# A change to a kernel

A Trainium2 kernel in Tile. Each change is traced through the code before it is run; then its result is given, and at the end why.

## The inputs

From the reference program:

~~~python
D_MODEL = 1024
BATCH = 1
SEQ = 256
DEPTH = 2
DEC_BATCH = 1
DEC_SEQ = 512
PAST_LEN = 128
N_META = 16
BLOCK = 128
WINDOW = 128
ROPE_THETA = 500000.0
MLA_HEADS = D_MODEL // 64
MLA_NOPE = 64
MLA_ROPE = 32
MLA_V = 64
MLA_KV_RANK = 4 * MLA_NOPE
MLA_Q_RANK = 3 * MLA_KV_RANK
GQA_Q_HEADS = 16
GQA_KV_HEADS = 4
GQA_GROUP = GQA_Q_HEADS // GQA_KV_HEADS
GQA_HEAD_DIM = D_MODEL // GQA_Q_HEADS
GQA_ROT = GQA_HEAD_DIM // 4
D_FF = 4 * D_MODEL
N_MLA_LAYERS = (DEPTH + 1) // 2
N_GQA_LAYERS = DEPTH // 2
DN_ALPHA = (2.0 * DEPTH) ** 0.25
DN_BETA = (8.0 * DEPTH) ** -0.25
LN_EPS = 1e-5
RMS_EPS = 1e-6
NEG_INF = -1e30
kernel_name = 'hybrid_mla_swa_sink_encoder'
_drawn_inputs = setup_inputs
def setup_inputs(seed: int = 0) -> dict:
    key = jax.random.key(seed)
    ks = jax.random.split(key, 20)
    def nrm(k, shape, scale):
        return jax.random.normal(k, shape, jnp.float32) * scale
    d = D_MODEL
    a, g = N_MLA_LAYERS, N_GQA_LAYERS
    qkv_out = (GQA_Q_HEADS + 2 * GQA_KV_HEADS) * GQA_HEAD_DIM
    return {
        'x_prompt': nrm(ks[0], (BATCH, SEQ, d), 1.0),
        'x_sample': nrm(ks[1], (DEC_BATCH, DEC_SEQ, d), 1.0),
        'meta_tokens': nrm(ks[2], (N_META, d), 1.0),
        'mla_w_in': nrm(ks[3], (a, d, MLA_Q_RANK + MLA_KV_RANK + MLA_ROPE), d ** -0.5),
        'mla_g_q': 1.0 + nrm(ks[4], (a, MLA_Q_RANK), 0.02),
        'mla_w_uq': nrm(ks[5], (a, MLA_Q_RANK, MLA_HEADS * (MLA_NOPE + MLA_ROPE)), MLA_Q_RANK ** -0.5),
        'mla_g_kv': 1.0 + nrm(ks[6], (a, MLA_KV_RANK), 0.02),
        'mla_w_ukv': nrm(ks[7], (a, MLA_KV_RANK, MLA_HEADS * (MLA_NOPE + MLA_V)), MLA_KV_RANK ** -0.5),
        'mla_w_o': nrm(ks[8], (a, MLA_HEADS * MLA_V, d), DN_BETA * (MLA_HEADS * MLA_V) ** -0.5),
        'gqa_w_qkv': nrm(ks[9], (g, d, qkv_out), d ** -0.5),
        'gqa_sink': nrm(ks[10], (g, GQA_Q_HEADS), 0.5),
        'gqa_w_o': nrm(ks[11], (g, GQA_Q_HEADS * GQA_HEAD_DIM, d), DN_BETA * (GQA_Q_HEADS * GQA_HEAD_DIM) ** -0.5),
        'mlp_w1': nrm(ks[12], (DEPTH, d, D_FF), d ** -0.5),
        'mlp_w2': nrm(ks[13], (DEPTH, D_FF, d), DN_BETA * D_FF ** -0.5),
        'ln1_g': 1.0 + nrm(ks[14], (DEPTH, d), 0.02),
        'ln1_b': nrm(ks[15], (DEPTH, d), 0.02),
        'ln2_g': 1.0 + nrm(ks[16], (DEPTH, d), 0.02),
        'ln2_b': nrm(ks[17], (DEPTH, d), 0.02),
    }
def setup_inputs(seed=0):
    import zlib
    import numpy as np
    out = dict(_drawn_inputs(seed))
    spreads = {}
    factors = {'meta_tokens': 3.944, 'mla_g_q': 8.0, 'mla_g_kv': 8.0, 'gqa_sink': 22.857}
    for name, (base, spread) in spreads.items():
        noise = np.random.default_rng([zlib.crc32(name.encode()), seed]).standard_normal(out[name].shape)
        drawn = base * np.exp(spread * noise) if base else spread * noise
        out[name] = __import__('jax').numpy.asarray(drawn.astype(out[name].dtype))
    for name, factor in factors.items():
        out[name] = (out[name] * factor).astype(out[name].dtype)
    return out
~~~

## The kernel

This version passes the check below. Parts that the changes do not touch are left out, as marked.

~~~python
import math
from contextlib import ExitStack, nullcontext
import numpy as np
import concourse.bass as bass
import concourse.tile as tile
from concourse import mybir
from concourse._compat import with_exitstack
from concourse.masks import make_identity
F32 = mybir.dt.float32
F32R = mybir.dt.float32r
AF = mybir.ActivationFunctionType
ALU = mybir.AluOpType
# ... lines 13 to 17 left out
META = 16
HALF = 400
# ... lines 20 to 25 left out
BLOCKS = [
# ... lines 27 to 32 left out
]
MASK_OFF = [0, 272, 544, 816, 1216, 1616]
MASK_W = 1888
QCH = [[(0, 92), (92, 90), (182, 90)], [(0, 106), (106, 106), (212, 106), (318, 106), (424, 104)]]
UNITS = [[(0, 1, 2)], [(0, 1, 2), (3, 4)]]
IN_ORDER = [6, 7, 8, 0, 1, 2, 3, 4, 5]
# ... lines 39 to 45 stand in the diff
POOL_SQUARES = (2, 5)
POOL_SUMS = 6
SCALE_AHEAD = 3
ATT_PRIORITY, LN_PRIORITY = 30, 300
UP_FIRST = (3, 0, 1, 2)
UPN = len(UP_FIRST)
LAST = 28
GROUPS = [(j, j + 2) for j in range(UPN, LAST, 4)]
TURNS = {1: (0, 0), 2: (0, 1), 3: (1, 0), 5: (1, 1)}
DOWN_ORDERS = ((7, 1, 6, 5, 3, 4, 2), (1, 7, 6, 5, 3, 2, 4))
class Held:
    def __init__(self, tag, make, t=None):
# ... lines 58 to 63 stand in the diff
        self.busy = {}
        self.turns = {tag: [] for tag in bufs}
    def stage(self, tag, make):
        h = Held(tag, make)
        self.bufs[tag] = 1
        self.given[tag], self.turns[tag] = [], [h]
        h.after = set()
        return h
    def held(self, tag, make=None, t=None):
        h = Held(tag, make, t)
        if t is not None:
            self.given[tag].append(h)
        return h
    def task(self, engine, cost, run, reads=(), writes=(), new=(), port=False, ends=()):
        n, deps, held = len(self.tasks), set(), {}
        for x in (*reads, *writes):
            while isinstance(x, tuple):
                x = x[0]
            if isinstance(x, Held):
                held[id(x)] = x
        for h in new:
            self.turns[h.tag].append(h)
        for x in reads:
            w, r = self.last.setdefault(x, [[], []])
            deps.update(w)
            r.append(n)
        for x in writes:
            w, r = self.last.setdefault(x, [[], []])
            deps.update(r or w)
            self.last[x] = [[n], []]
        for h in held.values():
            h.left += 1
            deps.update(h.after)
        for h in ends:
            h.after.add(n)
        self.tasks.append((engine, cost, run, deps - {n}, list(held.values()), port or engine == "POOL"))
    def lag(self, i, k):
        a = self.tasks[i][0]
        return 0 if a == self.tasks[k][0] == "PE" else self.LAG[a]
    def forward(self, deps, after, late):
        tasks, n = self.tasks, len(self.tasks)
        line = [i for i in range(n) if tasks[i][0] == "PE"]
        done, begin, places = {}, {}, []
# ... lines 107 to 111 left out
        at = {id(h): h.t for v in self.given.values() for h in v}
        left = {}
        def start(i):
            e, held, port = tasks[i][0], tasks[i][4], tasks[i][5]
            t = max(ready[i], free[e], free["PORT"] if port else 0.0)
            for h in held:
# ... lines 118 to 123 left out
        while ready:
            starts = sorted((t, late[i], i) for i, t in ((i, start(i)) for i in ready) if t is not None)
            assert starts, "no task can be issued"
            t, _, i = starts[0]
            e, cost, _, _, _, port = tasks[i]
# ... lines 129 to 137 left out
            e, cost, _, _, held, port = tasks[i]
# ... lines 139 to 143 left out
            if port:
                free["PORT"] = t + cost
            for h in held:
                if id(h) not in at:
                    turns[h.tag].remove(h)
                    _, at[id(h)], before = slots[h.tag].pop(0)
                    if before is not None:
                        places.append((before, i))
                left[id(h)] = left.get(id(h), h.left) - 1
                if left[id(h)] == 0:
                    slots[h.tag].append((t + cost + self.LAG[e], at[id(h)], i))
                    slots[h.tag].sort(key=lambda s: s[0])
            for k in after[i]:
                wait[k] -= 1
                if wait[k] == 0:
                    ready[k] = max(done[d] + self.lag(d, k) for d in deps[k])
        assert len(begin) == n
        return begin, at, places
    def order(self, rounds=8):
        tasks, n = self.tasks, len(self.tasks)
        deps = [set(t[3]) for t in tasks]
        line = [i for i in range(n) if tasks[i][0] == "PE"]
        for a, b in zip(line, line[1:]):
            deps[b].add(a)
        after = [[] for _ in range(n)]
        for i in range(n):
            for d in deps[i]:
                after[d].append(i)
        users = {}
        for i, t in enumerate(tasks):
            for h in t[4]:
                users.setdefault(id(h), []).append(i)
        turns = [[] for _ in range(n)]
        for tag, b in self.bufs.items():
            all_ = self.given[tag] + self.turns[tag]
            for x, y in zip(all_, all_[b:]):
                k = users[id(y)][0]
                for i in users[id(x)]:
                    if i < k:
                        turns[i].append(k)
        late = [0.0] * n
        for i in reversed(range(n)):
            late[i] = min([late[k] - self.lag(i, k) for k in after[i] + turns[i]], default=0.0) - tasks[i][1]
        first = min(late)
        late = [x - first for x in late]
        best = None
        for _ in range(rounds):
            begin, at, places = self.forward(deps, after, late)
            end = max(begin[i] + tasks[i][1] for i in begin if tasks[i][0] == "PE")
            if best is None or end < best[0]:
                best = (end, begin, at)
            more = [list(v) for v in after]
            for a, b in places:
                more[a].append(b)
            stop = dict.fromkeys((*self.LAG, "PORT"), end)
            late = [0.0] * n
            for i in sorted(range(n), key=lambda i: -begin[i]):
                e, cost, port = tasks[i][0], tasks[i][1], tasks[i][5]
                t = min([late[k] - self.lag(i, k) for k in more[i]], default=end)
                t = min(t, stop[e], stop["PORT"] if port else end) - cost
                late[i] = t
                stop[e] = t + (cost / 2 if e == "SP" else 0)
                if port:
# ... lines 207 to 217 stand in the diff
                        k = self.at[id(h)]
                        if isinstance(k, int) and (h.tag, k) not in tiles:
                            tiles[h.tag, k] = self.own[h.tag](k)
# ... lines 221 to 227 stand in the diff
        self.raw_bufs, self.ahead = raw_bufs, ahead
        self.places = {None: (pool, "wsp", split_bufs)}
        self.ready = {}
        self.next = 0
    def load(self, parts=1):
        nc = self.nc
        i = self.next
        key, src, n, where = self.specs[i]
# ... lines 236 to 240 left out
        def part(a, b):
            nc.sync.dma_start(raw[:, a:b], src[:, a:b])
            nc.scalar.copy(sp[:, 0, a:b], raw[:, a:b])
            nc.vector.tensor_tensor(sp[:, 1, a:b], raw[:, a:b], sp.bitcast(F32)[:, 0, a:b], ALU.subtract)
        self.parts = [lambda a=a: part(a, a + n // parts) for a in range(0, n, n // parts)]
        if parts == 1:
            self.parts.pop()()
        assert key not in self.ready, key
        self.ready[key] = (i, sp)
        self.next += 1
        return True
    def give(self, key, sp):
        assert self.specs[self.next][0] == key
        self.ready[key] = (self.next, sp)
        self.next += 1
    def get(self, key, ahead=None, keep=False):
        while key not in self.ready:
            assert self.load(), key
# ... lines 259 to 261 left out
        while self.next <= min(i + (self.ahead if ahead is None else ahead), len(self.specs) - 1):
# ... lines 263 to 265 left out
def merged(*parts):
    lists = [list(p) for p in parts]
    order = sorted((((i + 0.5) / len(l), k, i) for k, l in enumerate(lists) for i in range(len(l))))
    for _, k, i in order:
        lists[k][i]()
@with_exitstack
def tile_encoder(ctx: ExitStack, tc: tile.TileContext, ins: dict, y):
    nc = tc.nc
    V, S, G = nc.vector, nc.scalar, nc.gpsimd
    def pool(name, bufs=1, space=None, side=None, stack=ctx):
        kw = dict(name=name, bufs=bufs, reuse_waits="tile")
        if space is not None:
            kw["space"] = space
        if side is not None:
            kw["side"] = side
        return stack.enter_context(tc.tile_pool(**kw))
# ... lines 282 to 316 left out
    def use(key, src, n=1024, where=None):
# ... lines 318 to 325 left out
    for hf in range(2):
# ... lines 327 to 345 left out
    def after(a, b):
# ... lines 347 to 355 left out
    def rstd_bcast(tp, sums, n, count, eps, nm, marks=None):
# ... lines 357 to 359 left out
        for i in range(m):
            for j, v in enumerate(sums):
                last = nc.tensor.matmul(st[:w, i : i + 1], v[:, i * w : (i + 1) * w], ones, start=j == 0, stop=j == len(sums) - 1)
# ... lines 363 to 402 left out
    for _ in range(7):
# ... lines 404 to 407 left out
    cp = pool("cp", stack=att)
# ... lines 409 to 412 left out
    with ExitStack() as st:
# ... lines 414 to 418 left out
        for _ in range(3):
# ... lines 420 to 437 left out
        for o in IN_ORDER:
            w = W.get(("in", o))
            for h in range(2):
# ... lines 441 to 451 left out
                which, first = (0, o == 0) if o < 6 else (1, o == 6)
# ... lines 453 to 484 left out
    ROPE = (64, 0)
# ... lines 486 to 494 left out
    def krope(s):
        for ka, kb in ((272, 400), (400, 800)) if s == 1 else ((0, 272),):
            for e in range(2):
                rows = slice(ROPE[e], ROPE[e] + 32)
# ... lines 499 to 536 left out
    def qnope(s, p, a, b):
        c0, n = SEQ[s][1], b - a
        ps = ps_p(f"qn{s}{p}{a}")
        gemm(ps[:, :n], wq[p], 6, P, 0, cq, (c0 + a, c0 + b))
        for e in range(2):
            rows = slice(64 * e, 64 * e + 64)
# ... lines 543 to 545 left out
    def knope(s, p, a, b):
# ... lines 547 to 549 left out
        ps = ps_p(f"kn{s}{p}{a}")
        gemm(ps[:, :n], wkv[g], 2, 256, (p % 2) * P, ckv, (c0 + a, c0 + b))
        for e in range(2):
            rows = slice(64 * e, 64 * e + 64)
# ... lines 554 to 563 left out
        ps = ps_p(f"v{s}{g}{b0}")
# ... lines 565 to 572 left out
        ps = ps_p(f"vm{g}")
# ... lines 574 to 597 left out
    def soft_items(s, p, u, no, out):
# ... lines 599 to 603 left out
        def one(j, c, es):
# ... lines 605 to 613 left out
            for e in es:
                rows = slice(0, 96) if e == 0 else slice(0, P)
# ... lines 616 to 640 left out
    def av_items(s, p, u, no, Pt):
# ... lines 642 to 649 left out
        def tmain(j, e):
# ... lines 651 to 655 left out
            if s == 1:
                src = [Pt[2 * j + e][:qm, META + k * P : META + (k + 1) * P] for k in range(4)]
                dst = t["PT"][:, e, :, cols]
            else:
                src = [Pt[j][:qm, x, META + k * P : META + (k + 1) * P] for x in range(2) for k in range(2)]
# ... lines 661 to 675 left out
        def avs():
            vt, vm = V_[s, g], vmz[g % 2]
# ... lines 678 to 742 left out
        w, ps = eo[o]
# ... lines 744 to 747 left out
    last = [[lambda k=k: osplit(0, k) for k in ks] for ks in ((0,), (1, 2), (3, 4), (5, 6))]
# ... lines 749 to 751 left out
    first = [lambda: vchunk(0, 0, 0), lambda: vmeta(0), k_piece(0, 0, 0), query_scale]
# ... lines 753 to 803 left out
    for hf in range(2):
# ... lines 805 to 825 left out
    def mlp_middle(mp, sqp, late_sum, T, n, l, tiles, yt=None):
        plan = Plan(
            {"wsp": 3, "wraw": 3, "wx": 1, "w22": 1, "h2": 14, "sq": 6, "w": 8},
            {
                "h2": lambda k: h2_tile(mp, f"{l}_{k}", n),
                "sq": lambda k: sq_tile(sqp, f"{l}_{k}"),
                "w": lambda k: ps_w(f"w{l}_{k}"),
# ... lines 833 to 835 left out
        MM = 183 if n == HALF else 174
        ENGINE = {"DVE": V, "POOL": G}
        plan.busy = {"DVE": 1300.0, "ACT": 300.0, "POOL": 300.0}
        c0 = (0, 0) if l == 0 else (META, 0)
        def new(tag, make=None):
            return plan.held(tag, make)
        def weights(nm):
            return new("wsp", lambda: wp.tile([P, 2, 1024], F32R, tag="wsp", name=f"wsp{nm}", bufs=3))
        def raw(src, nm, tag="wraw"):
# ... lines 845 to 857 left out
        def add(out, a, b, op, engine, get, cost=None):
            def run():
                o, x, y = get()
                ENGINE[engine].tensor_tensor(o, x, y, op)
            plan.task(engine, cost, run, reads=[*a, *b], writes=out)
# ... lines 863 to 928 left out
        def layer_norm():
# ... lines 930 to 936 left out
            def mean():
                plan.task("PE", 690, lambda: nc.tensor.matmul(pm.t[:, :HALF], part, total.t, start=True, stop=True), reads=[total], writes=[pm], new=[pm])
                for o in range(8):
# ... lines 940 to 942 left out
                    if o > 1:
                        v = vs[o % 2]
                        on, cost = ("POOL", 852) if o in POOL_SQUARES else ("DVE", 570)
                        plan.task(on, cost, lambda on=on, v=v, d=d: ENGINE[on].tensor_tensor(v.t, v.t, d.t, ALU.add), reads=[v, d], writes=[v], port=True)
            def sums():
                def run():
                    for i in range(4):
                        for j, v in enumerate(vs):
                            nc.tensor.matmul(st.t[:100, i : i + 1], v.t[:, i * 100 : (i + 1) * 100], ones, start=j == 0, stop=j == 1)
# ... lines 952 to 955 left out
                def run():
                    for i in range(4):
                        nc.tensor.matmul(rb.t[:, i * 100 : (i + 1) * 100], rst[:100, i : i + 1].to_broadcast([100, P]), ident[:100, :100], start=True, stop=True)
# ... lines 959 to 976 left out
        def right_operands(k):
            b12, b22, b11, b21 = [(lambda hf=hf, o=o: acc[:, hf, o, c0[hf] : c0[hf] + n], ("acc", hf, o)) for hf in range(2) for o in (k, 4 + k)]
            def made(X, i, a, b, name, at):
# ... lines 980 to 992 left out
        def up_slab(j, hf, w, steps=(range(8),), between=None):
            ps, d = bank(f"uf{l}_{j}{hf}"), tmp(f"f{l}_{j}{hf}")
            for i, ks in enumerate(steps):
                def run(ks=ks):
                    for k in ks:
                        a = k * P
                        mm3(ps.t[:, :n], w.t[:, 0, a : a + P], w.t[:, 1, a : a + P], h[0][:, hf, k, :n], h[1][:, hf, k, :n], k == 0, k == 7)
# ... lines 1000 to 1011 left out
                    def run(ps=ps, a=a):
                        for o in range(4):
                            nc.tensor.transpose(ps.t[:, o * P : (o + 1) * P], acc[:, hf, 4 * q + o, a : a + P], ident)
# ... lines 1015 to 1025 left out
        def up_pair(j, operands, beside=None):
# ... lines 1027 to 1031 left out
                def run():
                    for k in range(4):
                        a = c.start + k * P
                        mm3(
                            ps.t[:, :n], w.t[:, 0, a : a + P], w.t[:, 1, a : a + P], x[0][:, k0 + k, :n], x[1][:, k0 + k, :n],
                            start and k == 0, stop and k == 3, skip_group_check=True,
                        )
                reads = [*wparts(w, c), *acts(X[1], X[2], range(k0, k0 + 4))]
                plan.task("PE", 12 * MM, run, reads=reads, writes=[ps], new=[ps] if fresh else [])
            def copy(d, ps, f=AF.Copy):
                plan.task("ACT", 500, (lambda: S.copy(d.t[:, :n], ps.t[:, :n])) if f is AF.Copy else (lambda: S.activation(d.t[:, :n], ps.t[:, :n], f)), reads=[ps], writes=[d], new=[d])
# ... lines 1043 to 1054 left out
            X, Y, Z = bank(f"ux{l}_{j}"), bank(f"uy{l}_{j}"), bank(f"uz{l}_{j}")
# ... lines 1056 to 1096 left out
        def down_weights(g, npair):
            w = 512 * npair
            c = slice(0, w)
            src = ins[f"w2b_{l}"][g]
# ... lines 1101 to 1129 left out
        def down_group(g, ops, pairs):
            W7 = {}
            X, Y, Z = ([bank(f"{x}{l}_{g}{q}") for q in range(NQ)] for x in "xyz")
# ... lines 1133 to 1135 left out
                    def run(q=q):
                        for p in ps:
                            op, s, e = ops[p], start and p == 0, stop and p == len(ops) - 1
                            if l == 0:
                                a = p * 512 + q * P
                                mm3(banks[q].t[:, :n], w.t[:, 0, a : a + P], w.t[:, 1, a : a + P], op[x].t[:, 0], op[x].t[:, 1], s, e, skip_group_check=True)
                            else:
                                a = slice(p * 512, (p + 1) * 512)
                                t = slice(q * P, (q + 1) * P)
                                mm3(banks[q].t, op[x].t[:, 0, t], op[x].t[:, 1, t], w.t[:, 0, a], w.t[:, 1, a], s, e, skip_group_check=True)
# ... lines 1146 to 1151 left out
            begin = {1: (X, True, False, 0, 1), 7: (Y, True, False, 1, 0)}
# ... lines 1153 to 1169 left out
        def down_first():
            c, behind = slice(0, 1024), []
# ... lines 1172 to 1177 left out
            if l == 0:
                for i in range(4):
                    w = tile(i)
                    for hf, oo in [(hf, oo) for hf in range(2) for oo in range(2)]:
                        ps, o = bank(f"da{i}{oo}{hf}"), 2 * i + oo
                        def run(w=w, ps=ps, hf=hf, oo=oo):
                            for k in range(4):
                                x, a = F[k, hf].t, k * 256 + oo * P
                                mm3(ps.t[:, :n], w.t[:, 0, a : a + P], w.t[:, 1, a : a + P], x[:, 0], x[:, 1], k == 0, k == 3)
                        plan.task("PE", 12 * MM, run, reads=reads(w, hf), writes=[ps], new=[ps])
                        accumulate(acc[:, hf, o], ps, ("acc", hf, o))
                return
            for r in range(2):
                ws = [tile(2 * r + i) for i in range(2)]
                banks = {}
                for i, t in [(i, t) for t in range(6) for i in range(2)] if r == 0 else [(i, t) for a in (0, 3) for i in range(2) for t in range(a, a + 3)]:
                    if r == i == 0 and t in TURNS:
                        turn(*TURNS[t])
                        for f in behind:
                            f()
                        behind.clear()
                    if i == 0:
                        banks[t] = bank(f"da{r}{t}")
                    def run(w=ws[i], ps=banks[t], i=i, t=t):
                        tok = slice(t % 3 * P, (t % 3 + 1) * P)
                        for k in range(2):
                            x, a = F[2 * i + k, t // 3].t, slice(k * 512, k * 512 + 512)
                            mm3(ps.t, x[:, 0, tok], x[:, 1, tok], w.t[:, 0, a], w.t[:, 1, a], i == k == 0, i == k == 1, skip_group_check=True)
                    plan.task("PE", 6 * 227, run, reads=reads(ws[i], t // 3), writes=[banks[t]], new=[banks[t]] if i == 0 else [])
                    if i == 1:
                        z, name = place(r, t % 3, t // 3)
                        add = lambda z=z, ps=banks[t], name=name: accumulate(z, ps, name)
                        if r == t == 0:
                            behind.append(add)
                        else:
                            add()
# ... lines 1214 to 1228 left out
        for g, js in enumerate(GROUPS):
            down_group(g, [{} for _ in js], js)
        for j in range(LAST, 32, 2):
            up_pair(j, None)
        ahead = []
        for i in range(3):
            c = slice(0, 1024)
# ... lines 1236 to 1243 stand in the diff
            W.give(("dn", 7, i), w.t)
    mlp = ExitStack()
    mp = pool("mp", stack=mlp)
    tx = pool("tx", stack=l0, side="right")
    T = [tx.tile([P, 3, 4, HALF], F32R, tag=f"t{i}", name=f"t{i}") for i in range(2)]
    tiles = {}
# ... lines 1250 to 1252 left out
    NH = 384
    right = [ExitStack() for _ in range(3)]
    xs = [pool("hx1", stack=right[0], side="right"), pool("hx0", stack=right[1], side="right")][::-1]
    H = [[xs[hf].tile([P, 8, HALF], F32R, tag=f"hb{hf}{i}", name=f"hb{hf}{i}") for i in range(2)] for hf in range(2)]
# ... lines 1257 to 1261 left out
    sub, common, first, second = (ExitStack() for _ in range(4))
    at = {}
    def open_projections():
# ... lines 1265 to 1269 left out
        at["V"] = kvp.tile([P, 6, 256], F32, tag="v1", name="v1")
        at["Vm"] = kvp.tile([64, 2, 2, 2, 64], F32, tag="vm1", name="vm1")
        G.memset(at["Vm"], 0.0)
# ... lines 1273 to 1279 left out
    def open_attention():
# ... lines 1281 to 1283 left out
        at["a"] = pool("apa", stack=first)
# ... lines 1285 to 1289 left out
    def open_norm():
        for x in (second, first, common, sub):
            x.close()
        h1p = pool("h1p", stack=h1s, side="right")
        at["h"] = [h1p.tile([P, 2, 8, NH], F32R, tag=f"hc{i}", name=f"hc{i}") for i in range(2)]
# ... lines 1295 to 1298 left out
    def attention1():
        plan = Plan(
# ... lines 1301 to 1308 left out
        plan.busy = {"DVE": 700.0, "ACT": 700.0, "POOL": 300.0}
        DVE, ACT, POOL = lambda n: 150 + 1.05 * n, lambda n: 170 + 0.835 * n, lambda n: 185 + 1.67 * n
        MM = {400: 183, 384: 174, 256: 119}
        both = lambda *names: [(x, y) for x in names for y in ("hi", "lo")]
        st1 = plan.stage("projections", open_projections)
        st2 = plan.stage("attention", open_attention)
        st3 = plan.stage("wide", open_wide)
        st4 = plan.stage("norm", open_norm)
        def new(tag, make=None):
            return plan.held(tag, make)
        def split_to(out, view, name, reads, n, ends=()):
# ... lines 1320 to 1324 left out
        def weights(src, nm, tag="wsp"):
            w = src.shape[-1]
            r = new("wraw", lambda: wp.tile([P, 1024], F32, tag="wraw", name=f"wraw{nm}", bufs=3))
            where = {"wsp": (wp, 3), "wh": (lnp, 1)}[tag]
            d = new(tag, lambda: where[0].tile([P, 2, 1024], F32R, tag=tag, name=f"{tag}{nm}", bufs=where[1]))
            plan.task("SP", 3.6 * w, lambda: nc.sync.dma_start(r.t[:, :w], src), writes=[r], new=[r])
            plan.task("ACT", ACT(w), lambda: S.copy(d.t[:, 0, :w], r.t[:, :w]), reads=[r], writes=[(d, "hi")], new=[d])
            plan.task(
                "DVE", DVE(w), lambda: V.tensor_tensor(d.t[:, 1, :w], r.t[:, :w], d.t.bitcast(F32)[:, 0, :w], ALU.subtract),
                reads=[r, (d, "hi")], writes=[(d, "lo")], port=True,
            )
            return d
        def layer_norm(nm, hf, z, n, gi, bi, ss, out, name, tag, st=(), ends=()):
            pm, sb, rb = (new("w") for _ in range(3))
            sq = [new(tag) for _ in range(8)]
# ... lines 1340 to 1342 left out
            def mean():
                plan.task("PE", 690, lambda: nc.tensor.matmul(pm.t[:, :n], part, ss(), start=True, stop=True), reads=[("ss", hf), *st], writes=[pm], new=[pm], ends=ends)
                for o in range(8):
# ... lines 1346 to 1348 left out
                    plan.task("ACT", ACT(n), lambda o=o, d=d: S.activation(d.t[:, :n], z[:, o], AF.Square), reads=[key, *st], writes=[d], new=[d], ends=ends)
                    if o > 1:
                        v = vs[o % 2]
                        on, e, cost = ("POOL", G, POOL(n)) if o in POOL_SQUARES else ("DVE", V, DVE(n))
                        plan.task(on, cost, lambda e=e, v=v, d=d: e.tensor_tensor(v.t[:, :n], v.t[:, :n], d.t[:, :n], ALU.add), reads=[v, d], writes=[v], port=True, ends=ends)
            def sums():
                def run():
                    for i in range(n // g):
                        for j, v in enumerate(vs):
                            nc.tensor.matmul(sb.t[:g, i : i + 1], v.t[:, i * g : (i + 1) * g], ones, start=j == 0, stop=j == 1)
                plan.task("PE", 700, run, reads=vs, writes=[sb], new=[sb], ends=ends)
# ... lines 1360 to 1362 left out
            def scale():
                def run():
                    for i in range(n // g):
                        nc.tensor.matmul(rb.t[:, i * g : (i + 1) * g], rst[:g, i : i + 1].to_broadcast([g, P]), ident[:g, :g], start=True, stop=True)
                plan.task("PE", 760, run, reads=[("rst", nm)], writes=[rb], new=[rb])
# ... lines 1368 to 1377 left out
        wd = [plan.held("wsp", None, W.get(("dn", 7, i), 0)) for i in range(3)]
        wd.append(weights(ins["w2c_0"][3], "h", "wh"))
        ssb = [new("ssb", lambda hf=hf: lnb.tile([P, HALF], F32, tag="ssb", name=f"ssb{hf}", bufs=1)) for hf in range(2)]
        def down(hf, o, between=None):
            w, ps, a0 = wd[o // 2], new("w"), o % 2 * P
            def run():
                for k in range(4):
                    t, a = tiles[LAST + k][hf], k * 256 + a0
                    mm3(ps.t[:, :HALF], w.t[:, 0, a : a + P], w.t[:, 1, a : a + P], t[:, 0], t[:, 1], k == 0, k == 3)
            plan.task("PE", 12 * MM[HALF], run, reads=[w, *both(w)], writes=[ps], new=[ps], ends=[st1])
            z = acc[:, hf]
            plan.task("DVE", DVE(HALF), lambda: V.tensor_tensor(z[:, o], z[:, o], ps.t[:, :HALF], ALU.add), reads=[ps], writes=[("acc", hf, o)])
            if o:
                sb_ = ssb[hf]
                if o == 1:
                    plan.task("POOL", POOL(HALF), lambda: G.tensor_tensor(sb_.t, z[:, 0], z[:, 1], ALU.add), reads=[("acc", hf, 0), ("acc", hf, 1)], writes=[("ss", hf), sb_], new=[sb_])
                else:
                    on, e, cost = ("POOL", G, POOL(HALF)) if o < POOL_SUMS else ("DVE", V, DVE(HALF))
                    plan.task(on, cost, lambda: e.tensor_tensor(sb_.t, sb_.t, z[:, o], ALU.add), reads=[("acc", hf, o), sb_], writes=[("ss", hf)], port=True)
        def out_b(hf):
# ... lines 1398 to 1403 stand in the diff
            ps = new("w")
            end = [st2, st3] if hf == 0 else [st3]
            cols = slice(hf * HALF + c0, (hf + 1) * HALF)
            def out():
                if kind == "q":
# ... lines 1409 to 1411 left out
            def step(ks):
                def run():
                    for k in ks:
                        a = k * P
                        mm3(ps.t[:, :n], w.t[:, 0, a : a + P], w.t[:, 1, a : a + P], H[hf][0][:, k, c0:], H[hf][1][:, k, c0:], k == 0, k == 7)
                plan.task("PE", 6 * MM[n], run, reads=[w, *both(w, *[("H", hf, k) for k in ks])], writes=[ps], new=[ps] if ks[0] == 0 else [], ends=end)
                if ks[-1] < 7:
                    return
                rt = new("rt", lambda: xs[1].tile([P, HALF], F32, tag="rt", name=f"rt{kind}{c}{hf}", bufs=2))
                sh = new("sh", lambda: xs[1].tile([P, HALF], F32, tag="sh", name=f"sh{kind}{c}{hf}", bufs=1))
                plan.task(
                    "DVE", DVE(n), lambda: V.tensor_tensor(rt.t[:, :n], ps.t[:, :n], cos1[hf][:, c0:], ALU.mult),
                    reads=[ps, ("rope", 0, hf)], writes=[rt], new=[rt], ends=end,
                )
                plan.task("DVE", DVE(n), lambda: V.stream_shuffle(sh.t[:, :n], ps.t[:, :n], SWAP8), reads=[ps], writes=[sh], new=[sh])
                plan.task(
                    "POOL", 197 + 2.1 * n, lambda: G.tensor_tensor(sh.t[:, :n], sh.t[:, :n], sin1[hf][:, c0:], ALU.mult),
                    reads=[sh, ("rope", 1, hf)], writes=[sh], ends=end,
# ... lines 1430 to 1437 stand in the diff
                def run(ps=ps, a=a, m=m):
# ... lines 1439 to 1455 stand in the diff
            wide = w == HALF
            nm_ = f"{cp}{b}"
            ap = lambda: at["c"]
            if wide:
                SM = new("smb", lambda: at["b"].tile([P, 4 * HALF], F32, tag="smb", name=f"smb{nm_}", bufs=3))
# ... lines 1461 to 1465 left out
            stages = [st2, st3] if wide else [st2]
            sm = lambda: SM.t[:, : 4 * w].rearrange("p (i w) -> p i w", w=w)
            hs = slice(4 * cp, 4 * cp + 4)
            for ci in range(2):
                ps = [new("w") for _ in range(2)]
                def run(ci=ci, ps=ps):
                    Q, K = at["Q"][cp], at["K"]
                    for x, (i, j) in enumerate(((0, 0), (0, 1), (1, 0))):
                        for gi in range(2):
                            rows = slice(64 * gi, 64 * gi + 64)
                            nc.tensor.matmul(ps[gi].t[:, :w], Q[rows, i, ci, q0 : q0 + P], K[j][rows, gp2, k0 : k0 + w], start=x == 0, stop=x == 2)
                reads = both(("q", 2 * cp + ci, hf), *[("k", gp2, x) for x in kh])
                plan.task("PE", 3 * (120 if w == 272 else 181) + 100 * (1 - ci), run, reads=[st1, *reads], writes=ps, new=ps, ends=[st4])
                for gi in range(2):
                    i = 2 * gi + ci
                    def run(i=i, ps=ps[gi]):
                        mk = at["mask0"] if b == 0 else mask.t[:, MASK_OFF[b] - MASK_OFF[1] : MASK_OFF[b] - MASK_OFF[1] + w]
                        V.tensor_tensor_reduce(sm()[:, i], ps.t[:, :w], mk, 1.0, -3e38, ALU.add, ALU.max, rm.t[:, i : i + 1])
                    plan.task(
                        "DVE", 190 + 1.05 * w, run, reads=[ps[gi], *stages, *([mask] if b else [])], writes=[(SM, i), (rm, i)],
                        new=[SM, rm] if i == 0 else [], ends=[st4],
                    )
            e4 = range(4)
            plan.task(
                "DVE", 160, lambda: V.scalar_tensor_tensor(nm.t, rm.t, -GSCALE, at["nsink"][:, hs], ALU.mult, ALU.min),
                reads=[(rm, i) for i in e4], writes=[nm], new=[nm], ends=[st4],
            )
            plan.task("DVE", 160, lambda: V.tensor_tensor(es.t, at["sink"][:, hs], nm.t, ALU.add), reads=[nm], writes=[es], new=[es])
            for i in e4:
                plan.task(
                    "ACT", 260 + 0.835 * w,
                    lambda i=i: S.activation(sm()[:, i], sm()[:, i], AF.Exp, bias=nm.t[:, i : i + 1], scale=GSCALE, accum_out=rs.t[:, i : i + 1]),
                    reads=[nm, (SM, i)], writes=[(SM, i), (rs, i)], new=[rs] if i == 0 else [], ends=[st4],
                )
            plan.task("ACT", 200, lambda: S.activation(es.t, es.t, AF.Exp), reads=[es], writes=[es])
            plan.task("DVE", 160, lambda: V.tensor_tensor(rs.t, rs.t, es.t, ALU.add), reads=[(rs, i) for i in e4] + [es], writes=[(rs, "r")])
            plan.task("DVE", 180, lambda: V.reciprocal(rs.t, rs.t), reads=[(rs, "r")], writes=[(rs, "r")], ends=[st4])
# ... lines 1503 to 1518 left out
            for i in e4:
# ... lines 1520 to 1523 left out
                on, cost = ("POOL", POOL(w)) if i in GQA_POOL else ("DVE", 220 + 0.52 * w)
                plan.task(on, cost, f, reads=[(rs, "r")], writes=[(SM, i)], port=True, ends=[st4])
            return SM, pk
        def transposes(cp, b, SM, pk):
            _, _, w, _, kbs, _ = BLOCKS[b]
# ... lines 1529 to 1537 left out
            def run(ps=ps):
                for ci in range(2):
                    nc.tensor.transpose(ps.t[:64, ci * P : (ci + 1) * P], pk.t[:, ci * 64 : ci * 64 + 64], ident)
            plan.task("PE", 220, run, reads=[pk], writes=[ps], new=[ps])
            plan.task("ACT", ACT(256), lambda ps=ps: S.copy(PTm.t, ps.t[:64, : 2 * P]), reads=[ps], writes=[PTm], new=[PTm], ends=[st4])
            for x, s0 in enumerate(range(0, len(slots), 4)):
                ps = new("w")
                def run(s0=s0, ps=ps):
                    for n, (gi, k, ci) in enumerate(slots[s0 : s0 + 4]):
                        a = (2 * gi + ci) * w + kbs[k][1]
                        nc.tensor.transpose(ps.t[:, n * P : (n + 1) * P], SM.t[:, a : a + P], ident)
                reads = [(SM, 2 * gi + ci) for gi, _, ci in slots[s0 : s0 + 4]]
                plan.task("PE", 440, run, reads=reads, writes=[ps], new=[ps], ends=[st4])
                plan.task("ACT", ACT(512), lambda s0=s0, ps=ps: S.copy(PT.t[:, s0 * P : s0 * P + 512], ps.t), reads=[ps], writes=[(PT, x)], new=[PT] if x == 0 else [], ends=[st4])
            return PT, PTm, nk
        def outputs(cp, b, PT, PTm, nk):
            q0, _, _, _, kbs, ms = BLOCKS[b]
            gp2 = cp // 2
            ps = new("w")
            def run():
                av = ps.t
                for k in range(nk):
                    for gi in range(2):
                        gc = (2 * gp2 + gi) * 64
                        a = (gi * nk + k) * 256
                        nc.tensor.matmul(
                            av[64 * gi : 64 * gi + 64, :256], at["V"][:, kbs[k][0], gc : gc + 64], PT.t[:, a : a + 256],
                            start=k == 0, stop=False, skip_group_check=True,
                        )
                for gi in range(2):
                    nc.tensor.matmul(av[64 * gi : 64 * gi + 64, :256], at["Vm"][:, ms, gp2, gi], PTm.t, start=False, stop=True, skip_group_check=True)
            reads = [*[(PT, x) for x in range(nk)], PTm, *[("v", k[0]) for k in kbs], *[("vm", ms, x) for x in range(2)]]
            plan.task("PE", 435 * (nk + 1) + 200, run, reads=reads, writes=[ps], new=[ps], ends=[st4])
            out = lambda: (at["Q"][cp][:, 0, :, q0 : q0 + P], at["Q"][cp][:, 1, :, q0 : q0 + P])
            split_to(out, lambda: ps.t[:, :256].rearrange("p (c q) -> p c q", q=P), ("o", cp, b), [ps], 256)
        ssc = new("ssc", lambda: at["q"].tile([P, HALF], F32, tag="ssc", name="ssc"))
        def project(hf, o, w):
            c0, n = (META, NH) if hf == 0 else (0, HALF)
            ps = new("w")
            z = acc[:, hf, :, c0:]
            def step(ks):
                def run():
                    cols = slice(hf * HALF + c0, (hf + 1) * HALF)
                    for k in ks:
                        a, O = k * P, at["Q"][k // 2]
                        mm3(ps.t[:, :n], w.t[:, 0, a : a + P], w.t[:, 1, a : a + P], O[:, 0, k % 2, cols], O[:, 1, k % 2, cols], k == 0, k == 7)
                reads = both(*[("o", cp, 3 * hf + b) for cp in {k // 2 for k in ks} for b in range(3)])
                plan.task("PE", 3 * len(ks) * MM[n], run, reads=[w, *both(w), *reads], writes=[ps], new=[ps] if ks[0] == 0 else [])
                if ks[-1] == 7:
                    plan.task("DVE", DVE(n), lambda: V.scalar_tensor_tensor(z[:, o], z[:, o], ALPHA, ps.t[:, :n], ALU.mult, ALU.add), reads=[ps], writes=[("acc", hf, o)])
                    if o:
                        on, e, cost = ("POOL", G, POOL(n)) if o < POOL_SUMS else ("DVE", V, DVE(n))
                        s = (lambda: ssc.t[:, :n]) if hf == 0 else (lambda: at["late"][:, :n])
                        place = [ssc] if hf == 0 else ["late"]
                        reads = [("acc", hf, o), *([("acc", hf, 0)] if o == 1 else []), *([] if hf == 0 else [st4])]
                        plan.task(
                            on, cost, lambda: e.tensor_tensor(s(), z[:, 0] if o == 1 else s(), z[:, o], ALU.add),
                            reads=reads, writes=[*place, ("ss", 2 + hf)], new=place if hf == 0 and o == 1 else [], port=True,
                            )
            return [lambda ks=ks: step(ks) for ks in (range(k, k + 2) for k in range(0, 8, 2))]
        wq = lambda c, x="": weights(ins["w_q"][c], f"q{c}{x}")
        for hf in range(2):
# ... lines 1600 to 1606 left out
            if o in after0:
                after0[o]()
        for c in range(2):
            w = wq(c)
            for i, f in enumerate(rope("q", c, 0, w)):
                f()
# ... lines 1613 to 1619 stand in the diff
                f()
                if (c, i) == (2, 0):
                    sums1()
                if (c, i) == (2, 2):
                    scale1()
            if c >= FIRST_Q:
                for f in rope("q", c, 1, w):
                    f()
        for c in range(2):
            w = weights(ins["w_k"][c], f"k{c}")
# ... lines 1630 to 1678 stand in the diff
        for o in range(8):
            w = weights(ins["w_o1"][o], f"o1{o}")
            for i, f in enumerate(project(1, o, w)):
                f()
# ... lines 1683 to 1690 stand in the diff
    attention1()
    sub.close()
    l1.close()
    h, sqp, late_sum = at["h"], at["sqp"], at["late"]
    mlp = ExitStack()
    tx = pool("tx1", stack=h1s, side="right")
    T = [tx.tile([P, 3, 4, NH], F32R, tag=f"t{i}", name=f"t1{i}") for i in range(2)]
# ... lines 1698 to 1701 left out
    mlp_middle(mp, sqp, late_sum, T, NH, 1, tiles, yt)
    W.places["last"] = W.places[None]
# ... lines 1704 to 1707 left out
    W.places["held"] = (fin, "wl", 1)
    w = [W.get(("dn", 7, i)) for i in range(4)]
    for t in range(6):
        z = yt[t]
        st6 = fin.tile([P, 2, 6], F32, tag="st6", name=f"st6_{t}", bufs=2)
        for r in range(2):
# ... lines 1714 to 1720 left out
            V.tensor_tensor(z[:, c], z[:, c], ps, ALU.add)
# ... lines 1722 to 1731 left out
        for i in range(2):
            c = slice(i * 512, (i + 1) * 512)
            if t < 5:
                S.mul(z[:, c], z[:, c], rs)
                G.tensor_tensor(z[:, c], z[:, c], gbc[:, 1, c], ALU.add)
            else:
                V.scalar_tensor_tensor(z[:, c], z[:, c], rs, gbc[:, 1, c], ALU.mult, ALU.add)
# ... lines 1739 to 1770 left out
def _layout(a):
# ... lines 1772 to 1795 left out
    wv = _cols(w[:, 1280:], 8)
# ... lines 1797 to 1801 left out
    for l in range(2):
        d[f"w1_{l}"] = chunks(a["mlp_w1"][l])
        w2 = a["mlp_w2"][l]
        rows = lambda j, c=slice(None): w2[j * 128 : (j + 1) * 128, c]
# ... lines 1806 to 1829 left out
def kernel(**inputs):
# ... lines 1831 to 1835 left out
    feed, ins = {}, {}
    for name, a in arrays.items():
        feed[f"in_{name}_dram"] = a
        ins[name] = nc.dram_tensor(f"in_{name}_dram", a.shape, mybir.dt.from_np(a.dtype), kind="ExternalInput").ap()
# ... lines 1840 to 1845 left out
~~~

## The check

Each version is built for the chip and then run in the instruction-level simulator with its race detector on. The run must end, and the outputs must be finite and agree with the reference within bounds. A version can fail by a data race, a semaphore race, a deadlock, NaN or inf, wrong values, a read of memory that it has not written, or a refusal by the build. The simulator fills memory that was never written with NaN and refuses most reads of bytes that still belong to an earlier tile. Tile gives a tile its slot at its first write; tiles of one tag take their slots in the order in which the code first writes them, while other ready work may be reordered; a deadlock over slots is found when the kernel is built. The race detector takes semaphore waits and drains, with what follows from them, as order. Queue order serves between TensorE's matmuls and transposes, except in the row-tile case below; on another engine it does not order a compute instruction's write after an earlier compute instruction's read, whatever the distance. It also counts as data races, when nothing orders them, two engines on one PSUM bank and 32-partition quadrant, reads included; two matmuls from different row tiles of one tiling mode into one bank and quadrant; and two Pool instructions in which different Q7 cores both read or both write the same 16 partitions, the cores being counted from each operand's start partition. A wait on an engine's compute instruction covers its earlier compute instructions. Most reads of SBUF or PSUM bytes last written under another tensor's name are refused, padding included.

## Change 1, to the kernel above

~~~diff
--- before.py
+++ after.py
@@ -39,7 +39,7 @@
 FIRST_Q = 5
 ITEMS = [(cp, b) for b in range(3) for cp in range(4)] + [(cp, 5) for cp in range(4)] + [(cp, b) for cp in range(4) for b in (3, 4)]
 BEHIND_T, BEHIND_A = 2, 1
-KEEP = 2
+BESIDE = (3000, 2000, 2000, 2000, 2800, 2800, 2800)
 GQA_POOL = (1, 3)
 PROBS, TRANSPOSE_LAG = 5, 3
 EARLY = 4
@@ -58,6 +58,7 @@
         self.tag, self.make, self.t, self.left, self.fresh, self.after = tag, make, t, 0, True, ()
 class Plan:
     LAG = {"PE": 190, "DVE": 70, "ACT": 70, "POOL": 90, "SP": 0}
+    last = {}
     def __init__(self, bufs, own):
         self.bufs, self.own, self.tasks, self.last = bufs, own, [], {}
         self.given = {tag: [] for tag in bufs}
@@ -207,11 +208,12 @@
                     stop["PORT"] = t
         self.begin, self.at = best[1:]
         return sorted(self.begin, key=lambda i: self.begin[i])
-    def issue(self):
+    def issue(self, behind=None):
         order = self.order()
+        first, last = Plan.last, {}
         tiles = {}
         for i in order:
-            _, _, run, _, held, _ = self.tasks[i]
+            e, _, run, _, held, _ = self.tasks[i]
             for h in held:
                 if h.t is None:
                     if h.tag in self.own:
@@ -221,7 +223,12 @@
                         h.t = tiles[h.tag, k] if isinstance(k, int) else k
                     else:
                         h.t = h.make()
-            run()
+            f = getattr(run(), "ins", None)
+            if f is not None:
+                if behind is not None and e in first:
+                    behind(f, first.pop(e))
+                last[e] = f
+        Plan.last = last
 class Weights:
     def __init__(self, nc, pool, specs, raw_bufs, split_bufs, ahead):
         self.nc, self.pool, self.specs = nc, pool, specs
@@ -1236,8 +1243,9 @@
             r, w = raw(ins[f"w2c_{l}"][i], f"{l}c{i}"), weights(f"{l}c{i}")
             split_weights(w, c, r, c)
             ahead.append(w)
+            w.left += 1
         with tc.manual_schedule(engines={mybir.EngineType.PE, mybir.EngineType.DVE, mybir.EngineType.Activation, mybir.EngineType.Pool, mybir.EngineType.SP}):
-            plan.issue()
+            plan.issue(after if l else None)
         for j in range(LAST, 32):
             tiles[j] = [x.t for x in tiles[j]]
         for i, w in enumerate(ahead):
@@ -1398,6 +1406,7 @@
             return lambda o: (H[hf][0][:, o], H[hf][1][:, o])
         mean0, sums0, scale0 = layer_norm("b0", 0, acc[:, 0], HALF, 2, 3, lambda: ssb[0].t, out_b(0), "H", "sqb", [ssb[0]], [st2])
         mean1, sums1, scale1 = layer_norm("b1", 1, acc[:, 1], HALF, 2, 3, lambda: ssb[1].t, out_b(1), "H", "sqb", [ssb[1]], [st2])
+        made = set()
         def rope(kind, c, hf, w):
             c0 = META if kind == "q" and hf == 0 else 0
             n = HALF - c0
@@ -1430,8 +1439,10 @@
                 )
                 plan.task("DVE", DVE(n), lambda: V.tensor_tensor(rt.t[:, :n], rt.t[:, :n], sh.t[:, :n], ALU.add), reads=[rt, sh], writes=[rt], port=True)
                 split_to(out, lambda: rt.t[:, :n], (kind, c, hf), [rt, st1], n, ends=[st3])
+                made.add((kind, c, hf))
             return [lambda ks=ks: step(ks) for ks in (range(k, k + 2) for k in range(0, 8, 2))]
         def values(hf, wv):
+            steps = []
             for kind, i, a in [(("m", 0, 0), ("b", 0, 16), ("b", 1, 144), ("b", 2, 272)), (("b", 3, 0), ("m", 1, 128), ("b", 4, 144), ("b", 5, 272))][hf]:
                 ps = new("w")
                 m = META if kind == "m" else P
@@ -1439,17 +1450,21 @@
                     for k in range(8):
                         r = [wv[k // 4].t[:, x, (k % 4) * 256 : (k % 4 + 1) * 256] for x in range(2)]
                         mm3(ps.t[:m, :256], H[hf][0][:, k, a : a + m], H[hf][1][:, k, a : a + m], r[0], r[1], k == 0, k == 7)
-                reads = [*wv, *both(*wv), *both(*[("H", hf, k) for k in range(8)])]
-                plan.task("PE", 24 * MM[256], run, reads=reads, writes=[ps], new=[ps], ends=[st2, st3] if hf == 0 else [st3])
-                if kind == "b":
-                    plan.task("ACT", ACT(256), lambda ps=ps, i=i: S.copy(at["V"][:, i], ps.t[:, :256]), reads=[ps, st1], writes=[("v", i)])
-                else:
+                def step(kind=kind, i=i, ps=ps, run=run):
+                    reads = [*wv, *both(*wv), *both(*[("H", hf, k) for k in range(8)])]
+                    plan.task("PE", 24 * MM[256], run, reads=reads, writes=[ps], new=[ps], ends=[st2, st3] if hf == 0 else [st3])
+                    if kind == "b":
+                        plan.task("ACT", ACT(256), lambda: S.copy(at["V"][:, i], ps.t[:, :256]), reads=[ps, st1], writes=[("v", i)])
+                        return
                     for x in range(2):
                         rows = slice(32 * x, 32 * x + META)
-                        src = lambda ps=ps: ps.t[:META, :256].rearrange("p (a b c) -> p a b c", a=2, b=2)
-                        plan.task("ACT", 350, lambda x=x, i=i, rows=rows, src=src: S.copy(at["Vm"][rows, i, :, x], src()[:, :, x]), reads=[ps, st1], writes=[("vm", i, x)])
+                        src = lambda: ps.t[:META, :256].rearrange("p (a b c) -> p a b c", a=2, b=2)
+                        plan.task("ACT", 350, lambda x=x, rows=rows: S.copy(at["Vm"][rows, i, :, x], src()[:, :, x]), reads=[ps, st1], writes=[("vm", i, x)])
+                steps.append(step)
+            return steps
         mask = new("mask", lambda: at["c"].tile([P, MASK_W - MASK_OFF[1]], F32, tag="mask", name="mask"))
         def scores(cp, b):
+            assert {("q", 2 * cp + i, b // 3) for i in range(2)} <= made
             q0, k0, w, mo, kbs, _ = BLOCKS[b]
             hf = b // 3
             gp2 = cp // 2
@@ -1613,7 +1628,8 @@
                 if (c, i) == (0, 3):
                     mean1()
         wv = [weights(ins["w_v"][i], f"v{i}") for i in range(2)]
-        values(0, wv)
+        for f in values(0, wv):
+            f()
         for c in range(2, 8):
             w = wq(c)
             for i, f in enumerate(rope("q", c, 0, w)):
@@ -1630,49 +1646,50 @@
             for hf in range(2):
                 for f in rope("k", c, hf, w):
                     f()
-        wv = [weights(ins["w_v"][i], f"v{i}b") for i in range(2)]
-        values(1, wv)
         plan.task("SP", 3700, lambda: nc.sync.dma_start(mask.t, ins["mask"][:, MASK_OFF[1] :]), reads=[st2], writes=[mask], new=[mask])
         def fill():
+            wv = [weights(ins["w_v"][i], f"v{i}b") for i in range(2)]
+            for f in values(1, wv):
+                yield 24 * MM[256], f
             for c in range(FIRST_Q):
                 w = wq(c, "b")
                 for f in rope("q", c, 1, w):
-                    f()
-                    yield "q", c
+                    yield 6 * MM[HALF], f
+            yield 0, None
             for o in range(8):
                 w = weights(ins["w_o1"][o], f"o0{o}")
                 for f in project(0, o, w):
-                    if o < 8 - KEEP:
-                        f()
-                        yield "o", o
-                    else:
-                        kept.append(f)
-            yield "end", 0
-        kept = []
+                    yield 6 * MM[NH], f
         steps = fill()
-        n_q, n_o = 4 * FIRST_Q, 4 * (8 - KEEP)
         behind = BEHIND_T + BEHIND_A
-        begin = 12 + behind
         soft, turned = {}, {}
-        done = 0
+        time, done = 0.0, 0.0
+        through = False
+        def some(upto):
+            nonlocal done, through
+            while done < upto and not (through and n < 12 + behind):
+                cost, f = next(steps)
+                done += cost
+                if f is None:
+                    through = True
+                else:
+                    f()
         for n in range(len(ITEMS) + behind):
             if n < len(ITEMS):
+                cp, b = ITEMS[n]
+                while not {("q", 2 * cp + i, b // 3) for i in range(2)} <= made:
+                    some(done + 1)
                 soft[n] = scores(*ITEMS[n])
-            upto = -(-n_q * min(n + 1, 14) // 14) if n < begin else n_q + -(-n_o * (n + 1 - begin) // (len(ITEMS) + behind - begin))
-            half = (upto - done + 1) // 2
-            def some(k):
-                for _ in range(k):
-                    next(steps)
-            some(half)
+            time += BESIDE[min(n // 4, len(BESIDE) - 1)]
+            some(time - BESIDE[0] / 2)
             if 0 <= n - BEHIND_T < len(ITEMS):
                 turned[n - BEHIND_T] = transposes(*ITEMS[n - BEHIND_T], *soft.pop(n - BEHIND_T))
-            some(upto - done - half)
-            done = upto
+            some(time)
+            if n == 12 + behind - 1:
+                time = done
             if 0 <= n - behind < len(ITEMS):
                 outputs(*ITEMS[n - behind], *turned.pop(n - behind))
-        for _ in steps:
-            pass
-        for f in kept:
+        for _, f in steps:
             f()
         mean2, sums2, scale2 = layer_norm("c0", 0, acc[:, 0, :, META:], NH, 4, 5, lambda: ssc.t[:, :NH], lambda o: (at["h"][0][:, 0, o], at["h"][1][:, 0, o]), "h", "sqc", [ssc, st4])
         after1 = {(0, 3): mean2, (2, 2): sums2, (3, 0): scale2}
@@ -1683,8 +1700,10 @@
                 if (o, i) in after1:
                     after1[o, i]()
         ahead = [weights(ins["w1_1"][j], f"up{j}") for j in UP_FIRST[:2]]
+        for w in ahead:
+            w.left += 1
         with tc.manual_schedule(engines={mybir.EngineType.PE, mybir.EngineType.DVE, mybir.EngineType.Activation, mybir.EngineType.Pool, mybir.EngineType.SP}):
-            plan.issue()
+            plan.issue(after)
         for j, w in zip(UP_FIRST, ahead):
             W.give(("up", j), w.t)
     psum_phase(w=8)
~~~

### Trace

1. Hunks in order.
 - `KEEP` goes and `BESIDE` (seven costs) comes.
 - `Plan` gains a class attribute `last`.
 - `issue` takes `behind`, records `run()`'s `.ins` per engine, and links the first recorded one to the previous plan's last.
 - In `mlp_middle`, `w.left += 1` on three `wsp` tiles and `plan.issue(after if l else None)`.
 - `made` is a set filled by `rope`.
 - `values` returns steps; `scores` asserts on `made`.
 - `values(0, wv)` runs its steps at once.
 - `values(1, ...)` moves into `fill`, which yields (cost, step); `some` paces by cost; `kept` goes.
 - `w.left += 1` on two `up` tiles, and `plan.issue(after)`.

2. Does the class attribute clash with the dependency table? `__init__` sets `self.last = {}` on each instance, and `task` uses `self.last.setdefault`. `issue` reads and writes only `Plan.last`, the class attribute, and its local `last`. The two never meet.

3. Can the new links form a cycle? The first plan (l = 0) passes None and leaves its last instructions. `attention1` links its first recorded PE, DVE, ACT, POOL and SP instructions to those, and the l = 1 plan links to `attention1`'s. `def run()` bodies such as `up_slab`'s return None, so `getattr(None, "ins", None)` skips them; lambdas return the instruction. Every link joins a later-emitted instruction to an earlier one under the same engine label, which agrees with program order. The body of `after` (lines 347-355) is left out, so its argument form is not confirmed. No printed line contradicts the call.

4. Does the extra `left` starve a tag? `forward` frees a slot only on `left[id(h)] == 0`, so these tiles hold their slots to the plan's end. The three tiles in `mlp_middle` are created immediately before `plan.issue`, and `wsp` has 3 slots; in `attention1` the two tiles are also the last `weights` calls. `turns[h.tag]` is filled in task order, so no later `wsp` tile waits behind them. `W.give` afterwards hands on tiles that nothing in the plan overwrites.

5. Closures in `values`: `step(kind=kind, i=i, ps=ps, run=run)` binds each trip's values, and `run(ps=ps, a=a, m=m)` does too. `src` reads `step`'s own `ps`, while `x` and `rows` are defaults. The four `new("w")` calls only build Held objects; a turn is queued by `plan.task(... new=[ps])` when the step runs. Shapes are unchanged: `"b"` writes `at["V"][:, i]`, and `"m"` writes `at["Vm"]` rows 0-15 and 32-47.

6. Who writes V and Vm before `outputs` reads them, now that `values(1)` is lazy? `values` places b3 at column 400, meta 1 at 528 and b4 at 544. A block 2 of width 272 from column 272 would cover b2, b3 and meta 1, so `outputs(cp, 2)` may read ("v", 3) and ("vm", 1, x). Those items are 8 to 11, output at n = 11 to 14. The fill's first four steps cost 24 * 119 = 2856 each, 11424 together. At n = 0..3 `time` grows by 3000 to 12000, and `some(time)` runs until `done` >= `time`, so all four have run by the end of n = 3. The first `outputs` at n = 3 follows `some(time)` as well. The readers come later in task order and get their dependency.

7. Queries of half 1: `rope` adds to `made` in the step with `ks[-1] == 7`, after `split_to`. The loop before makes c = 5, 6, 7 for half 1; fill makes 0..4 at 4 * 1098 = 4392 each, ending at 11424 + 21960 = 33384. Items 0-11 use half 0, all made. Item 12 needs q0 and q1 (20208), item 13 needs q2 and q3 (28992), item 14 needs q4 (33384). `while not {...} <= made: some(done + 1)` advances one step at a time. Could it spin with `through` set? `through` follows the None, which comes after all five queries are made, so the condition is already satisfied by then.

8. Projections of half 0 read ("o", cp, 0..2), written by `outputs` of items 0-11, the last at n = 14. `some` stops at None while `n < 12 + behind` = 15. At n = 14 `done` is 33384 and `time` is 32000, then `time = done`. At n = 15 `some(33884)` takes the None and the first `project` step, after item 11's `outputs` was created. The gate closes this read.

9. Can `next(steps)` raise StopIteration? The projections cost 32 * 6 * 174 = 33408, a total of 66792. From n = 15, `time` adds 2000, then four trips of 2800 twice, then three of 2800: 33384 + 2000 + 30800 = 66184 at n = 26. The 32nd step brings `done` to 66792, above that, and no further `next` is made. The largest index is min(26 // 4, 6) = 6, inside the tuple. The closing `for _, f in steps` finds no None left.

10. Stages depend on `ends` being complete when a reader is created, since `deps.update(h.after)` runs at creation. For st2, half-0 ropes, `values(0)` and the layer norms precede the loop, and the half-1 ropes and `values(1)` end only st3. For st3, the readers are wide blocks 3 and 4, items 16 and up, while all `values(1)` and half-1 query tasks exist by n = 14 and the key ropes earlier. For st4, the readers are `project(1, ...)` and the c0 norm, after the loop. Half-0 projections carry no st4 read and write `ssc`. So the wide pools cannot open over H or `rt` still in use.

11. Q is overwritten by attention outputs block by block; the writer depends on that block's scores through PT, so the move does not expose queries. The half-0 `project` reads only columns 16 to 399, while half-1 ropes write from 400. The accumulator write in `project` replaces `acc[:, 0]` under ("acc", 0, o), whose earlier readers in the norm are recorded.

12. Slots under the new order: v0b and v1b take two of three `wsp` slots, and q0b takes the third. The four values steps come before q0b's PE steps in PE order, so the pair is released without needing q0b. `w` turns follow task order, and each `w` tile is read by tasks created with it or at a later n as before. `forward` places a new user only after a slot is freed, and emission follows `begin`, so emitted writes follow the releasing reads. `mask` moved earlier keeps `reads=[st2]`.

13. Weighing: no printed step leads to a failure. The riskiest access is the half-0 projection's read of attention outputs, closed by `through and n < 12 + behind`; next is V block 3, closed by the 11424 spent by n = 3. The remaining doubt is the unseen `after`. The forecast is that the version passes.

Verdict before the run: it passes the check (chance of passing: 82 in 100).

### Result

The version passed the check.

## Why change 1 passed

A near version read memory that it had not written, or went out of bounds:

~~~text
RuntimeError: Attempt to read data for sbuf tensor q1_2_10454 (id: 820) accessed memory that's potentially conflicting with
  - h2_0_7_6343 (line 832, id: 619)
~~~

From that version to this one:

~~~diff
--- before.py
+++ after.py
@@ -1407,4 +1407,5 @@
         mean0, sums0, scale0 = layer_norm("b0", 0, acc[:, 0], HALF, 2, 3, lambda: ssb[0].t, out_b(0), "H", "sqb", [ssb[0]], [st2])
         mean1, sums1, scale1 = layer_norm("b1", 1, acc[:, 1], HALF, 2, 3, lambda: ssb[1].t, out_b(1), "H", "sqb", [ssb[1]], [st2])
+        made = set()
         def rope(kind, c, hf, w):
             c0 = META if kind == "q" and hf == 0 else 0
@@ -1439,4 +1440,5 @@
                 plan.task("DVE", DVE(n), lambda: V.tensor_tensor(rt.t[:, :n], rt.t[:, :n], sh.t[:, :n], ALU.add), reads=[rt, sh], writes=[rt], port=True)
                 split_to(out, lambda: rt.t[:, :n], (kind, c, hf), [rt, st1], n, ends=[st3])
+                made.add((kind, c, hf))
             return [lambda ks=ks: step(ks) for ks in (range(k, k + 2) for k in range(0, 8, 2))]
         def values(hf, wv):
@@ -1463,4 +1465,5 @@
         mask = new("mask", lambda: at["c"].tile([P, MASK_W - MASK_OFF[1]], F32, tag="mask", name="mask"))
         def scores(cp, b):
+            assert {("q", 2 * cp + i, b // 3) for i in range(2)} <= made
             q0, k0, w, mo, kbs, _ = BLOCKS[b]
             hf = b // 3
@@ -1674,4 +1677,7 @@
         for n in range(len(ITEMS) + behind):
             if n < len(ITEMS):
+                cp, b = ITEMS[n]
+                while not {("q", 2 * cp + i, b // 3) for i in range(2)} <= made:
+                    some(done + 1)
                 soft[n] = scores(*ITEMS[n])
             time += BESIDE[min(n // 4, len(BESIDE) - 1)]
~~~

A task depends only on writers already created: `w, r = self.last.setdefault(x, [[], []])`. The code therefore needs each half-1 query rope created before the scores that read it.

Pacing alone fails at item 14, `(2, 5)`, which reads ("q", 4, 1) and ("q", 5, 1). `time` is 28000 after n = 11, then 30000 and 32000. With steps of 1098 after 11424, `done` reaches 32286 at the end of n = 13. That is three of q4's four steps; the fourth, where `split_to` writes, ends at 33384.

Without the guard, `scores` finds no writer for ("q", 4, 1). The later rope write then takes the earlier read as its dependency (`deps.update(r or w)`), so the read must come first. It reads `at["Q"][2]` while those columns are unwritten and still hold earlier bytes. The message names `q1_2_10454` against `h2_0_7_6343`. That `q1_2` is `at["Q"][2]` is likely, since its allocation is not printed.

Here `while not {("q", 2 * cp + i, b // 3) for i in range(2)} <= made:` runs `some(done + 1)` once before item 14, finishing q4. Items 12 and 13 need no help: their queries end at 20208 and 28992. The assert in `scores` checks the same condition.

On a chip. No chip run of this version is shown, and a pass in the simulator leaves that open.

The trace in hindsight. Step 7 decided it: it names the `while` line and places q4's end at 33384, though it does not show that pacing alone stops at 32286. Step 8 is false twice. "`time` is 32000" at n = 14: it is 34000, after 28000 at n = 11 and three trips of 2000. "`some(33884)` takes the None": `some(34000)` takes it at n = 14, and `through` stops there; at n = 15 `some(33884)` takes only the first `project` step, and `some(35384)` a second. Its conclusion stands. Step 6 guesses block 2's columns from left-out `BLOCKS`; step 3 leaves `after` open, and step 11 relies on the left-out `out` of `rope`. The pass settles the doubt about `after` as far as the check goes.

To carry over. When tasks are created lazily by estimated cost and dependencies see only earlier tasks, compare cumulative cost with each reader's creation point, and look for a gate that forces the writer first.
